# A change to a kernel

A Trainium2 kernel in raw Bass. Each change is traced through the code before it is run; then its result is given, and at the end why.

## The inputs

From the reference program:

~~~python
D_MODEL = 1024
BATCH = 1
SEQ = 256
DEPTH = 2
HEAD_DIM = 64
NA_HEADS = 8
GQA_Q_HEADS = 8
GQA_KV_HEADS = 2
GRID_W = 64
NA_WIN_ROWS = 8
NA_WIN_COLS = 16
SWA_WINDOW = 128
SWA_BLOCK = 128
ROPE_THETA = 10000.0
PEER_HEADS = 8
PEER_N_KEYS = 128
PEER_N_EXPERTS = PEER_N_KEYS * PEER_N_KEYS
PEER_TOPK = 16
PEER_KEY_DIM = 256
PEER_CHUNK = 128
N_BRANCH = 2
EPS = 1e-6
NA_WIDTH = NA_HEADS * HEAD_DIM
GQA_Q_WIDTH = GQA_Q_HEADS * HEAD_DIM
GQA_KV_WIDTH = GQA_KV_HEADS * HEAD_DIM
IN_SPLITS = (NA_WIDTH, 2 * NA_WIDTH, 3 * NA_WIDTH,
             3 * NA_WIDTH + GQA_Q_WIDTH,
             3 * NA_WIDTH + GQA_Q_WIDTH + GQA_KV_WIDTH,
             3 * NA_WIDTH + GQA_Q_WIDTH + 2 * GQA_KV_WIDTH)
IN_COLS = IN_SPLITS[-1] + N_BRANCH * D_MODEL
CTX_LEN = 256
D_MIX = D_MODEL
W_ATTN = D_MIX // 4
W_FOURIER = D_MIX // 4
W_CONV = D_MIX // 4
W_POOL = D_MIX // 4
N_Q_HEADS = W_ATTN // HEAD_DIM
N_KV_HEADS = 2
Q_PER_KV = N_Q_HEADS // N_KV_HEADS
N_FOURIER_HEADS = 4
def setup_inputs(seed=0):
    out = dict(first_inputs(seed))
    for name, value in second_inputs(seed + 1).items():
        if name != "x":
            out[name + "_2"] = value
    return out
def setup_inputs(seed=0):
    import zlib
    import numpy as np
    out = dict(_drawn_inputs(seed))
    spreads = {}
    factors = {'norm_mix': 6.101,
     'gate_bias': 8.0,
     'qk_norm': 7.759,
     'na_rpb': 3.153,
     'swa_sink': 8.0,
     'norm_ffn': 5.435,
     'g_norm1_2': 5.109,
     'g_norm2_2': 10.591,
     'q_norm_g_2': 8.0,
     'k_norm_g_2': 8.0,
     'conv_dw_b_2': 55.588,
     'conv_ln_g_2': 64.0,
     'conv_ln_b_2': 64.0,
     'pool_scale_2': 7.326}
    for name, (base, spread) in spreads.items():
        noise = np.random.default_rng([zlib.crc32(name.encode()), seed]).standard_normal(out[name].shape)
        drawn = base * np.exp(spread * noise) if base else spread * noise
        out[name] = __import__('jax').numpy.asarray(drawn.astype(out[name].dtype))
    for name, factor in factors.items():
        out[name] = (out[name] * factor).astype(out[name].dtype)
    return out
~~~

## The kernel

This version passes the check below. Parts that the changes do not touch are left out, as marked.

~~~python
import math
from contextlib import ExitStack
import numpy as np
import concourse.bass as bass
from concourse import mybir
FP32 = mybir.dt.float32
U32 = mybir.dt.uint32
ALU = mybir.AluOpType
ACT = mybir.ActivationFunctionType
AX = mybir.AxisListType
P = 128
D = 1024
KD = D // P
T = 256
TT = T // P
DEPTH = 2
EPS = 1e-6
HD = 64
NA_HEADS = 8
GQA_HEADS = 8
GRID_W = 64
GRID_H = T // GRID_W
WIN_ROWS, WIN_COLS = 8, 16
SWA_WINDOW = 128
THETA = 10000.0
KEYS = 128
TOPK = 16
PEER_HEADS = 8
HALVES = 2 * PEER_HEADS
CONV = 31
CONV_PAD = CONV // 2
POOL_WINDOWS = (2, 4, 8, 16)
D_FF = 2816
KF = D_FF // P
N_MOD = 6 * KD
# ... lines 36 to 42 stand in the diff
TM_WIDE = WIDE
MOD_PAD = P // WIDE
MOD_ROUNDS = N_MOD // (WIDE * WIDE)
MOD_STEPS = MOD_ROUNDS * KD
MOD_FIRST, MOD_NORM = (1, 2), (2, 2)
MOD_UNITS = [[u for u in range(N_GATE) if l == 0 or u != 8] for l in range(DEPTH)]
MOD_TURN, MOD_MERGE, MOD_QUERY = 1, 1, 3
MOD_AHEAD = 2
GQA_ORDER = [h for pair in zip(range(4), range(4, 8)) for h in pair]
ATT2_ORDER = [0, 2, 1, 3]
def columns(parts):
    at, out = 0, {}
    for name, n in parts:
        out[name] = (at, n)
        at += n
    return out, at
C1, C1_N = columns([
    ("ones_d", P), ("head_mean", P), ("rot1", P), ("ident", P), ("iota16", TOPK), ("eps", 1), ("cond", 2 * KD)]
    + [(f"{n}{l}", w) for l in range(DEPTH) for n, w in (
        ("b_mod", N_MOD), ("g_mix", KD), ("g_ffn", KD), ("g_qk", 4), ("gate_bias", N_GATE), ("sink", GQA_HEADS),
        ("sub_keys", 2 * KEYS))]
    + [("cos1", 2 * T), ("sin1", 2 * T), ("swa_mask", 2 * T), ("na_mask", 2 * T)])
C1_FIXED = C1["cos1"][0]
C2, C2_N = columns([(f"{n}{l}", w) for l in range(DEPTH) for n, w in (
    ("g1", KD), ("g2", KD), ("g_q", 1), ("g_k", 1), ("dw_w", 2 * CONV), ("dw_b", 2),
    ("ln_g", 2), ("ln_b", 2), ("pool_scale", 2))] + [
    ("ones_c", P), ("dft_d", 2 * P), ("dft_n", 2 * TT * T), ("pool", len(POOL_WINDOWS) * TT * T),
    ("rot2", P), ("cos2", 2 * T), ("sin2", 2 * T)])
C2_VECTORS = C2["ones_c"][0]
C2_CONTEXT = C2["rot2"][0]
KEPT_QUERIES = (1, 2, 3, 4)
TILES_MIX1 = (N_MOD * KD + (N_QK1 + N_V1 + N_GATE) * KD + 2 * KD * 4 + KD * KD
              + (HALVES - 2 * len(KEPT_QUERIES)) * KD)
TILES_MIX2 = (N_FM2 + TM_WIDE) * KD + 4 + 2 + 4 + KD * KD
TILES_FFN2 = 2 * KF * KD + KD * KF
TILES_CONTEXT = (TILES_MIX2, TILES_FFN2 + 2 * KD)
TILES_L2 = (N_FM2 + TM_WIDE) * KD + 4 + 4 + 2 + KD * KD + 2 * KF * KD + KD * KF
def blocks(tiles):
    return -(-tiles // BT)
ENDS = [sum(blocks(TILES_MIX1 + TILES_CONTEXT[m]) for m in range(l + 1)) for l in range(DEPTH)]
N_BLOCKS = -(-sum(blocks(TILES_MIX1 + TILES_CONTEXT[l]) + blocks(TILES_L2) for l in range(DEPTH)) // RING) * RING
# ... lines 84 to 90 stand in the diff
Y_AT = 4
UP_AT = 8
SIDE_AT = 2
DIAGS = 8
CONTEXT_AT = (8, 4)
FFN_AT, FFO_AT = 18, 84
def beside(l, n):
    q, last = divmod(n, GROUP)
    beat = q - CONTEXT_AT[1]
    if l == 0 or last != GROUP - 1 or q % TILE_GROUPS < 2 * Y_AT:
        return False
    return FFO_AT <= beat < FFO_AT + 2 * KD or FFN_AT <= beat < FFO_AT and q % 2 == 1
def last_beside(l, t):
    return max(n for n in range(t * SLOTS, (t + 1) * SLOTS) if beside(l, n))
ON_PE = [[n for n in range(PICKS) if not beside(l, n)] for l in range(DEPTH)]
PLACE = [{n: p for p, n in enumerate(ON_PE[l])} for l in range(DEPTH)]
CONTEXT_FM = (5, 6, 7, 8, 0, 1, 2, 3, 4)
CONTEXT_UNITS = 8
TOKEN_FM = (5, 6, 7, 8, 0, 1, 2, 3, 4)
NORMS_AFTER = 8
TAPS_FIRST = 22
TAPS_BEFORE = {4: 3, 5: 4, 6: 4, 7: 4, 8: 3}
TAPS_THEN = 10
TAPS_LAST = 3
MIX_BEFORE = ("dft", "dft", "pool")
OUT_BESIDE = 4
OUT_BEFORE_PW, OUT_AFTER_PW = {("G1", 2): (2, 3), ("G0", 3): (6,), ("G1", 3): (7,)}, ((0, 1), (4, 5))
MIX_BETWEEN = {("G0", 0): ("dft",), ("G1", 0): ("pool",), ("G0", 1): ("mean",), ("G1", 1): ("four", "four"), ("G0", 2): ("var",),
               ("G1", 2): ("plin", "plin")}
PAIRS_AHEAD = 2
PROBS = 2 * (PAIRS_AHEAD + 1)
def context_items(l):
    beats = {}
    def put(beat, name, n=1):
        beats.setdefault(beat, []).extend([name] * n)
    if l == 0:
        put(2, "cnorm")
        for i in range(N_FM2):
            put(14 + 2 * i, "cfm")
        for j in range(3):
            put(27 + 2 * j, "chn")
        for t in range(TT):
            put(34 + 3 * t, "ctm")
        for u in range(CONTEXT_UNITS):
            put(38 + 3 * u, "cS")
            put(47 + 3 * u, "cT")
            put(51 + 3 * u, "cO")
        for beat, name in ((61, "cmean"), (64, "cdft"), (67, "cdft"), (70, "cpool"), (73, "cdft"), (74, "cpool"),
                           (77, "cfour"), (78, "cfour"), (79, "cplin"), (80, "cplin"), (81, "cvar"),
                           (89, "cpw"), (90, "cpw")):
            put(beat, name)
        for n in range(KD):
            put(94 + 2 * n, "cout")
    else:
        put(2, "cfnorm")
        for j in range(KF):
            put(FFN_AT + 3 * j, "cffn")
            put(FFN_AT + 3 * j + 1, "cffn")
        for n in range(KD):
            put(FFO_AT + 2 * n, "cffo")
        for beat, name in ((107, "cknorm"), (116, "ckey"), (117, "cval"), (120, "ckn")):
            put(beat, name)
    return beats
HEADS_FIRST = 4
LATE_PIECE = 3
def late_query(h):
    return (2 * KD * (h - HEADS_FIRST + 1) - 1) // LATE_PIECE
LATE_COPY = {late_query(h) + 1: h for h in range(HEADS_FIRST, PEER_HEADS)}
LATE_SCORE = {late_query(h) + 2: h for h in range(HEADS_FIRST, PEER_HEADS)}
LATE_END = max(LATE_SCORE)
# ... lines 161 to 167 stand in the diff
        nonlocal at
        table.setdefault(name, []).extend(range(at, at + n))
        at += n
    def attention(name, units, beside=None, layer=None):
        for kind, p in attention_order(units // 2)[PAIRS_AHEAD if beside else 0:]:
            if layer is not None:
                for between in MIX_BETWEEN.get((kind, p), ()):
                    add(f"{between}{layer}")
            if kind in "TO" or kind == "S" and beside:
                add(name + kind, 2)
            elif beside:
                add(beside)
    for l in range(DEPTH):
        for name, n in (("norm", 1), ("qk", 2), ("headnorm", 1), ("qk", 1), ("headnorm", 1), ("qk", 1), ("headnorm", 1),
                        ("qk", 1), ("headnorm", 1), ("qk", 1), ("headnorm", 1), ("attS", 2), ("qk", 1), ("headnorm", 2),
                        ("val", TT), ("attS", 2), ("rot", 2), ("val", 1), ("rot", 1)):
            add("att%dS" % l if name == "attS" else f"{name}{l}", n)
        attention(f"att{l}", N_GATE, f"gate{l}")
        add(f"branch{l}", 8)
        for name, n in (("out", 4), ("fnorm", 1)):
            add(f"{name}{l}", n)
        for name in QUERY_ORDER:
            add(f"{name}{l}")
        context = context_items(l)
        for q in range(GROUPS):
            if q in LATE_SCORE:
                add(f"score{l}")
            if q + 1 in LATE_COPY:
                add(f"query{l}")
            if q == ROWS_AT:
                add(f"rows{l}", 2)
            if q == TILE_GROUPS + UP_AT // GROUP:
                add(f"ytr{l}", 2)
            for name in context.get(q - CONTEXT_AT[l], ()):
                add(name)
        add(f"ytr{l}", 2)
    for l in range(DEPTH):
        for name, n in (("fm", 1), ("norm2_", 1), ("fm", NORMS_AFTER - 1), ("hn2_", 3), ("fm", N_FM2 - NORMS_AFTER),
                        ("tm", TT), ("rot2_", 2)):
            add(f"{name}{l}", n)
        for name in MIX_BEFORE:
            add(f"{name}{l}")
        attention(f"attx{l}", 8, layer=l)
        for name, n in (("pw", 2), ("out2_", KD - OUT_BESIDE), ("ffn", 1), ("fnorm2_", 1),
                        ("ffn", 2 * KF - 1), ("ffo", 8)):
            add(f"{name}{l}", n)
    return table
def attention_order(pairs):
    steps = [("S", p) for p in range(PAIRS_AHEAD)]
    for p in range(pairs):
        steps.append(("G0", p))
        steps.append(("T", p))
        if p + PAIRS_AHEAD < pairs:
            steps.append(("S", p + PAIRS_AHEAD))
        steps.append(("G1", p))
        steps.append(("O", p))
    return steps
ITEMS = item_table()
def program(nc, stream, consts1, consts2, x_in, ctx_in, na_bias, experts, out):
    ctx = ExitStack()
    with ctx:
        def sb(name, shape, dt=FP32):
            return ctx.enter_context(nc.sbuf_tensor(name, shape, dt))
        ring = sb("ring", [P, RING, BT, P])
        x1 = sb("x1", [P, KD, T])
        h1 = sb("h1", [P, KD, T])
        c1 = sb("c1", [P, C1_FIXED])
        lent = sb("lent", [P, C1_N - C1_FIXED])
        xc = sb("xc", [P, KD, T])
        key_c = sb("key_c", [P, DEPTH, T])
        val_c = sb("val_c", [P, DEPTH, TT, P])
        small = sb("small", [P, 4 * 512])
        mx = sb("mx", [P, PROBS, 2])
        neg_mx = sb("neg_mx", [P, PROBS, 2])
        total = sb("total", [P, PROBS, 2])
        sink_e = sb("sink_e", [P, PROBS, 2])
        arena = sb("arena", [P, ARENA])
        work = [ctx.enter_context(nc.psum_tensor(f"work{b}", [P, 512], FP32)) for b in range(4)]
        sc_t = sb("sc_t", [P, KD, MOD_PAD])
        mod_row = sb("mod_row", [P, 2, 512])
# ... lines 248 to 252 left out
        def carve(*shape):
# ... lines 254 to 256 left out
            assert used[0] <= ARENA, used[0]
# ... lines 258 to 282 left out
        rows = carve(ROWS, 2 * D)
# ... lines 284 to 300 left out
        expert = carve(PICKS).bitcast(U32)
        expd = carve(PICKS)
        ssum = carve(HEADS)
        gate = carve(PICKS)
        dot = carve(PICKS)
        gel = carve(PICKS)
# ... lines 307 to 406 left out
        block_full = [sem(f"block_full{s}") for s in range(RING)]
        block_free = [sem(f"block_free{s}") for s in range(RING)]
        rows_full = [sem(f"rows_full{s}") for s in range(ROWS)]
        rows_free = [sem(f"rows_free{s}") for s in range(ROWS)]
# ... lines 411 to 469 left out
        def _(sp):
            sp.dma_start(x1[:, :, :], x_in.rearrange("k p t -> p k t")).then_inc(sem("x_loaded"), 16)
            sp.wait_ge(sem("x_loaded"), 16)
            for s in range(RING):
                sp.dma_start(ring[:, s, :, :].rearrange("p a b -> p (a b)"), stream[s, :, :])\
                  .then_inc(block_full[s], 16)
            with sp.Fori(1, N_BLOCKS // RING) as i:
                for s in range(RING):
                    sp.wait_ge(block_free[s], i)
                    sp.dma_start(ring[:, s, :, :].rearrange("p a b -> p (a b)"),
                                 stream[bass.ds(i * RING + s, 1), :, :].rearrange("a p n -> p (a n)"))\
# ... lines 481 to 485 left out
        def _(pool):
# ... lines 487 to 489 left out
            for l in range(DEPTH):
# ... lines 491 to 514 left out
                for n in range(PICKS):
# ... lines 516 to 519 left out
                    if n == (LATE_END + 1) * GROUP + ROWS:
# ... lines 521 to 525 left out
                    m = l * PICKS + n
                    if m >= ROWS:
                        pool.wait_ge(rows_free[m % ROWS], m // ROWS)
                    pool.indirect_dma_start(rows[:, m % ROWS, :], None, experts[l],
                                            bass.IndirectOffsetOnAxis(ap=expert[:, n:n + 1], axis=0))\
                        .then_inc(rows_full[m % ROWS], 16)
                pool.wait_ge(bank_full, ITEMS["cout" if l == 0 else "cffo"][KD - 1] + 1)
                m = (l + 1) * PICKS - 1
                if l:
                    pool.dma_start(c2[:, 0:C2_VECTORS], consts2[:, 0:C2_VECTORS]).then_inc(sem("c2_loaded"), 16)
                    pool.wait_ge(rows_full[m % ROWS], 16 * (m // ROWS + 1))
# ... lines 537 to 553 left out
        def _(pe):
# ... lines 555 to 563 left out
            def tile():
                b, j = divmod(at[0], BT)
                if j == 0:
                    pe.wait_ge(block_full[b % RING], 16 * (b // RING + 1))
                at[0] += 1
                return ring[:, b % RING, j, :]
            def read(n=1):
                for end in range(at[0] - n + 1, at[0] + 1):
                    if end % BT == 0:
                        b = end // BT - 1
                        late = any(last - RING <= b < last for last in ENDS)
                        (kept if late else owed).append(block_free[b % RING])
            def tiles(n):
                b, j = divmod(at[0], BT)
                assert j + n <= BT
                if j == 0:
                    pe.wait_ge(block_full[b % RING], 16 * (b // RING + 1))
                at[0] += n
                return ring[:, b % RING, j:j + n, :].rearrange("p a b -> p (a b)")
# ... lines 583 to 619 left out
            def sum_of_part(name, part):
                b = bank(name)
                pe.wait_ge(sem("sq_part"), part)
                for i in range(2):
                    mm(b[:, 0:T], k1("ones_d"), sq_part[:, i * T:(i + 1) * T], i == 0, False)
# ... lines 625 to 686 left out
            for l in range(DEPTH):
# ... lines 688 to 712 left out
                sum_of_part(f"norm{l}", 2 * l + 1)
# ... lines 714 to 716 left out
                def head_sums(j):
                    w = 2 * T if j < 6 else T
                    b = bank(f"headnorm{l}", j)
                    pe.wait_ge(sem("sq_head"), 7 * l + j + 1)
                    mm(b[:, 0:w], k1("head_mean"), sq1[:, j, 0:w], inc=bank_full)
                def scores_of(p):
                    pe.wait_ge(sem(f"qk_normed{l}"), 4)
                    score_pair(f"att{l}", units, p)
                def rotate(j):
                    w = 2 * T if j < 2 else T
                    b = bank(f"rot{l}", j)
                    pe.wait_ge(sem(f"qk_normed{l}"), 5 + j)
                    src = qk1[:, 8 + 2 * j:10 + 2 * j, :].rearrange("p a b -> p (a b)")
                    mm(b[:, 0:w], k1("rot1"), src[:, 0:w], inc=bank_full)
                def behind_pair(j):
                    if j:
                        head_sums(j - 1)
                    if j == 5:
                        scores_of(0)
                pairs(f"qk{l}", N_QK1, KD, lambda k: h1[:, k, :], first=f"h_mix{l}", after=behind_pair)
                head_sums(6)
                wide = [bank(f"val{l}", t) for t in range(TT)]
                for k in range(KD):
                    w = tiles(WIDE)
                    for t in range(TT):
                        mm(wide[t][:, :], h1[:, k, t * P:(t + 1) * P], w, k == 0, k == KD - 1,
                           inc=bank_full if k == KD - 1 else None)
                    read(WIDE)
                scores_of(1)
                rotate(0)
                rotate(1)
                b = bank(f"val{l}", TT)
                ws = [tile() for _ in range(KD)]
                for t in range(TT):
                    for k in range(KD):
                        mm(b[:, t * P:(t + 1) * P], h1[:, k, t * P:(t + 1) * P], ws[k], k == 0, k == KD - 1,
                           inc=bank_full if (t == TT - 1 and k == KD - 1) else None)
                read(KD)
                rotate(2)
                attention(f"att{l}", units, prob, prob_t, (f"rotated{l}", 3, f"val{l}", TT),
                          f"gate{l}", mod_beside)
                mod_steps(MOD_TURN)
                copied(pe, f"att{l}O", 15)
                for j in range(4):
                    for half in range(2):
                        b = bank(f"branch{l}", 2 * j + half)
                        for a in range(2):
                            group(b[:, a * T:(a + 1) * T], 4, lambda k: o1[:, 4 * half + k, :], a == 1)
                    if j == 0:
                        mod_turn(0)
                mod_steps(MOD_MERGE)
                mod_turn(1)
                pe.wait_ge(sem("merged"), 4 * (l + 1))
                pairs(f"out{l}", KD, KD, lambda k: merged[:, k, :])
                sk = k1("sub_keys", l)
                def query(h):
                    b = bank(f"query{l}", h - 1)
                    pe.wait_ge(sem(f"query{h}_loaded"), 16 * (l + 1))
                    for half in range(2):
                        for k in range(KD):
                            if h == 1 and half == 0:
                                pe.wait_ge(sem("h_ffn_pool"), l * KD + k + 1)
                            mm(b[:, half * T:(half + 1) * T], kept_tile(h, half, k), h1[:, k, :], k == 0, k == KD - 1,
                               inc=bank_full if (half == 1 and k == KD - 1) else None)
                def score(h):
                    b = bank(f"score{l}", h - 1)
                    copied(pe, f"query{l}", h - 1)
                    for t in range(TT):
                        for half in range(2):
                            i = 2 * t + half
                            mm(b[:, i * KEYS:(i + 1) * KEYS], qp[:, 2 * h + half, t * P:(t + 1) * P],
                               sk[:, half * KEYS:(half + 1) * KEYS], inc=bank_full if i == 3 else None)
                def first_rows():
                    pe.wait_ge(sem("mod_set"), MOD_ROUNDS * (l + 1))
                    for k in range(KD):
                        transpose_to(tok[0][:, k, :], h1[:, k, 0:P], k1("ident"), sem("tok") if k == KD - 1 else None)
                def second_rows():
                    for a in range(2):
                        b = bank(f"rows{l}", a)
                        for i in range(4):
# ... lines 797 to 803 stand in the diff
                    at_diag = PLACE[l][n]
                    pe.wait_ge(sem(f"weighed{l}"), n + 1)
                    pe.wait_ge(rows_full[s], 16 * ((l * PICKS + n) // ROWS + 1))
                    half_done = sem("half_summed") if n == PICKS - 1 else None
                    for a in range(2):
                        mm(y_acc[t][:, a * 512:(a + 1) * 512], diag[:, at_diag % DIAGS, :], up[:, s, a * 512:(a + 1) * 512],
                           j == 0, j == SLOTS - 1 and (l == 0 or t == TT - 1), inc=rows_free[s] if a else half_done)
                def late_queries():
                    for h in range(HEADS_FIRST, PEER_HEADS):
                        b = bank(f"query{l}", h - 1)
                        held = h in KEPT_QUERIES
                        if held:
                            pe.wait_ge(sem(f"query{h}_loaded"), 16 * (l + 1))
                        for half in range(2):
                            for k in range(KD):
                                w = kept_tile(h, half, k) if held else tile()
                                mm(b[:, half * T:(half + 1) * T], w, h1[:, k, :], k == 0, k == KD - 1,
                                   inc=bank_full if (half == 1 and k == KD - 1) else None)
# ... lines 822 to 827 stand in the diff
                first_block = at[0] // BT
# ... lines 829 to 835 stand in the diff
                            if half == 0:
                                pe.wait_ge(sem("gx"), l * KD + k + 1)
                            mm(b[:, half * P:(half + 1) * P], ws[half * KD + k], gx[:, k, 0:P],
                               k == 0, k == KD - 1, inc=bank_full if (half == 1 and k == KD - 1) else None)
                        if half == 0:
                            sum_of_last(f"fnorm{l}", f"sq_ffn{l}")
                def first_query():
                    b = bank(f"q0_{l}", 1)
                    for half in range(2):
                        for k in range(KD):
                            mm(b[:, half * P:(half + 1) * P], ws[half * KD + k], gx[:, k, P:2 * P],
                               k == 0, k == KD - 1, inc=bank_full if (half == 1 and k == KD - 1) else None)
                def first_score(t):
                    b = bank(f"s0_{l}", t)
                    copied(pe, f"q0_{l}", t)
                    if t:
                        pe.wait_ge(sem("q0_scaled"), l + 1)
                    for half in range(2):
                        mm(b[:, half * KEYS:(half + 1) * KEYS], qp[:, half, t * P:(t + 1) * P],
                           sk[:, half * KEYS:(half + 1) * KEYS], inc=bank_full if half else None)
                first_query_raw()
                at[0] = ahead
                mod_steps(1)
                first_score(0)
                mod_steps(MOD_AHEAD - 1)
                at[0] = behind
                mod_steps(MOD_QUERY - MOD_AHEAD)
                assert mod_at[0] == MOD_STEPS
                first_query()
                owed.append(block_free[first_block % RING])
                mod_turn(2)
                query(1)
                first_score(1)
                first_rows()
                for h in range(2, HEADS_FIRST):
                    query(h)
                    score(h - 1)
                score(HEADS_FIRST - 1)
                late = late_queries()
                def add_side(t):
                    m = l * PICKS + last_beside(l, t)
                    pe.wait_ge(rows_free[m % ROWS], m // ROWS + 1)
                    for a in range(2):
                        mm(y_acc[t][:, a * 512:(a + 1) * 512], k1("ident"), y_side[:, a * 512:(a + 1) * 512],
                           False, t < TT - 1, inc=sem(f"summed{l}") if a else None)
                def add_up(t, a):
                    b = bank(f"ytr{l}", 2 * t + a)
                    pe.wait_ge(sem(f"y_row{l}"), 2 * t + a + 1)
                    if t == TT - 1 and a == 0:
                        owed.append(kept.pop(0))
                    for i in range(4):
                        transpose_to(b[:, i * P:(i + 1) * P], y_row[:, (4 * a + i) * P:(4 * a + i + 1) * P],
                                     k1("ident"), bank_full if i == 3 else owed.pop(0) if owed else None)
                def context_mixers():
                    kc = lambda name: k2(name, view=c2_c)
                    for beat in range(94 + 2 * KD):
                        i, odd = divmod(beat - 14, 2)
                        unit, phase = divmod(beat - 38, 3)
                        if beat == 2:
                            square_sum("cnorm", "sq_c", k1("ones_d"), lambda k: h_c[:, k, :], KD, T, 2)
                        elif 0 <= i < N_FM2 and not odd:
                            group(bank("cfm", i)[:, 0:T], KD, lambda k: h_c[:, k, :], True, ("h_c", 1) if i == 0 else None)
                        elif beat in (27, 29, 31):
                            j = (beat - 27) // 2
                            b = bank("chn", j)
                            pe.wait_ge(sem("sq_head_c"), j + 1)
                            mm(b[:, 0:T], k1("head_mean"), sq_c[:, j, :], inc=bank_full)
                        elif beat in (34, 37):
                            t = (beat - 34) // 3
                            b = bank("ctm", t)
                            if t == 0:
                                ws = [tiles(TM_WIDE) for _ in range(KD)]
                            for k in range(KD):
                                mm(b[:, 0:N_TM2 * P], h_c[:, k, t * P:(t + 1) * P], ws[k][:, 0:N_TM2 * P],
                                   k == 0, k == KD - 1, inc=bank_full if k == KD - 1 else None)
                            if t:
                                read(KD * TM_WIDE)
                        elif 38 <= beat < 75 and phase == 0 and unit < CONTEXT_UNITS + 3:
                            if unit >= 3:
                                u = unit - 3
# ... lines 916 to 1026 left out
                for t in range(TT):
                    if t:
                        pe.wait_ge(sem(f"dotted{l}"), TILE_GROUPS)
                    for j in range(SLOTS):
# ... lines 1031 to 1036 left out
                        if l and n == PICKS - 2 * GROUP:
# ... lines 1038 to 1197 left out
            at_end = N_BLOCKS // RING * 16
            for s in range(RING):
                pe.wait_ge(block_full[s], at_end)
        @block.scalar
        def _(act):
# ... lines 1203 to 1247 left out
            for l in range(DEPTH):
# ... lines 1249 to 1295 left out
                b = A.full(f"fnorm{l}")
                A.free(f(rnorm_f, b[:, 0:T], ACT.Sqrt, bias=k1("eps")), f"fnorm{l}")
# ... lines 1298 to 1317 left out
                def weigh_slots(ns):
                    c = slice(ns[0], ns[-1] + 1)
                    A.step(f(gel[:, c], dot[:, c], ACT.Gelu))
                    for n in ns:
# ... lines 1322 to 1326 left out
                        if place >= DIAGS:
                            m = l * PICKS + ON_PE[l][place - DIAGS]
                            act.wait_ge(rows_free[m % ROWS], m // ROWS + 1)
# ... lines 1330 to 1478 left out
                def sums_out(t, a):
                    m = l * PICKS + (t + 1) * SLOTS - 1
# ... lines 1481 to 1484 left out
                    elif l == 0 or t == TT - 1:
                        act.wait_ge(rows_free[m % ROWS], m // ROWS + 1)
# ... lines 1487 to 1619 left out
        def _(dve):
# ... lines 1621 to 1673 left out
            for l in range(DEPTH):
# ... lines 1675 to 1755 left out
                copied(dve, f"fnorm{l}", 0)
# ... lines 1757 to 1842 left out
                def dots(q):
# ... lines 1844 to 1849 left out
                    for n in range(q * GROUP, (q + 1) * GROUP):
                        m = l * PICKS + n
                        V.need(f"rows_full{m % ROWS}", 16 * (m // ROWS + 1))
                        row = down[:, m % ROWS, :].rearrange("p (k t) -> p k t", t=P)
# ... lines 1854 to 1857 left out
                def add_beside(n):
                    t, j = divmod(n, SLOTS)
                    m = l * PICKS + n
                    V.need(f"weighed{l}", n + 1)
                    V.need(f"rows_full{m % ROWS}", 16 * (m // ROWS + 1))
                    if not any(beside(l, m) for m in range(t * SLOTS, n)):
                        if t:
                            V.full(f"ytr{l}", 2 * t - 1)
                        ins = v.tensor_scalar(y_side, up[:, m % ROWS, :], gel[:, n:n + 1], None, ALU.mult)
                    else:
                        ins = stt(y_side, up[:, m % ROWS, :], gel[:, n:n + 1], y_side, ALU.mult, ALU.add)
                    ins.then_inc(rows_free[m % ROWS], 1)
                    V.need(f"rows_free{m % ROWS}", m // ROWS + 1)
# ... lines 1871 to 2359 left out
~~~

## The check

Each version is built for the chip and then run in the instruction-level simulator with its race detector on. The run must end, and the outputs must be finite and agree with the reference within bounds. A version can fail by a data race, a semaphore race, a deadlock, NaN or inf, wrong values, a read of memory that it has not written, or a refusal by the build. The simulator fills memory that was never written with NaN and refuses most reads of bytes that still belong to an earlier tile.

## Change 1, to the kernel above

~~~diff
--- before.py
+++ after.py
@@ -36,7 +36,7 @@
 SCALE = HD ** -0.5
 MASKED = -1e30
 BT = 16
-RING = 4
+RING = 3
 N_QK1, N_V1, N_GATE = 13, 5, 2 * KD
 N_FM2, N_TM2 = 9, 3
 WIDE = 4
@@ -84,7 +84,7 @@
 SLOTS = PEER_HEADS * TOPK
 PICKS = TT * SLOTS
 HEADS = TT * PEER_HEADS
-ROWS = 8
+ROWS = 9
 GROUP = 2
 GROUPS = PICKS // GROUP
 TILE_GROUPS = SLOTS // GROUP
@@ -161,7 +161,7 @@
 ROWS_AT = late_query(PEER_HEADS - 1)
 RANKED = (0, 3)
 QUERY_ORDER = ["q0_", "s0_", "q0_", "query", "s0_"] + ["query", "score"] * (HEADS_FIRST - 2) + ["score"]
-ARENA = 30960
+ARENA = 33008
 def item_table():
     at, table = 0, {}
     def add(name, n=1):
@@ -797,7 +797,7 @@
                             transpose_to(b[:, i * P:(i + 1) * P], h1[:, 4 * a + i, P:2 * P], k1("ident"),
                                          bank_full if i == 3 else None)
                 def slot(n):
-                    if PICKS - 4 <= n < PICKS - 1:
+                    if PICKS - RING <= n < PICKS - 1:
                         owed.append(kept.pop(0))
                     t, j = divmod(n, SLOTS)
                     s = (l * PICKS + n) % ROWS
@@ -822,6 +822,7 @@
                                 if not held:
                                     read()
                                 yield
+                sum_of_part(f"fnorm{l}", 2 * l + 2)
                 ahead = at[0]
                 assert ahead % BT == 0 and WIDE * WIDE == BT == 2 * KD
                 at[0] += MOD_AHEAD * BT
@@ -829,7 +830,6 @@
                 ws = [tile() for _ in range(2 * KD)]
                 behind = at[0]
                 def first_query_raw():
-                    sum_of_part(f"fnorm{l}", 2 * l + 2)
                     b = bank(f"q0_{l}", 0)
                     for half in range(2):
                         for k in range(KD):
~~~

### Trace

1. Hunks in order.
 - `RING` 4→3: `ring`, `block_full`, `block_free`, `N_BLOCKS`, the `late` test, the `Fori` count, `at_end`.
 - `ROWS` 8→9: `rows`, `rows_full`, `rows_free`, every `m % ROWS`, and the Pool test `n == (LATE_END + 1) * GROUP + ROWS`.
 - `ARENA` 30960→33008.
 - `slot(n)`: kept frees are taken for `PICKS - RING <= n`.
 - `sum_of_part(f"fnorm{l}", 2 * l + 2)` moves ahead of `ws = [tile() ...]`.

2. Space. A ring slot is 16·128·4 = 8192 bytes per partition; a row slot is 2048·4 = 8192. `ARENA` grows by 2048 words = 8192. SBUF use is unchanged, and the carve assertion gets exactly the added room. Two block semaphores go and two row semaphores come. Closed.

3. Block counts. `TILES_MIX1` = 384+272+64+64+64 = 848. The context parts are 178 and 544; `TILES_L2` = 706. Blocks: 65 + 87 + 45 + 45 = 242, rounded to 243 (before, 244). `ENDS` = [65, 152]. SP preloads 0..2, then i = 1..80 loads 3..242. `at_end` = 81·16 = 1296, matching 81 loads per slot. The padding block 242 waits for block 239's free; the old last block 243 waited for that same block. Closed.

4. Do the kept frees balance? Layer 0 keeps 62, 63, 64; layer 1 keeps 149, 150, 151. `slot` pops at n = 253 and 254, and `add_up` pops once at t = 1, a = 0: three. The old code had four and 3 + 1. Block 64 holds only two tiles and its closing line is left out; the old four pops require it to be in the list. No context tile is needed after these blocks: layer 0's last `cout` is beat 108, q = 116, and layer 1's `cval` is q = 121, both before n = 253. Closed on the printed lines.

5. Does the early fetch of the first query block deadlock? Let a = `ahead // BT`. `ws` waits for block a+2, whose slot was held by a−1 with three slots (by a−2 with four). `pairs(f"out{l}")` has just finished a−1, so its free can still be in `owed`. A `pe.wait_ge` on `block_full` before any further matmul would then never end. The moved `sum_of_part` issues two `mm` calls without `inc` ahead of that wait. The body of `mm` is left out, but `slot` and `add_up` show owed increments riding on instructions without their own, so the free of a−1 goes out. Its `sq_part` wait previously followed only tile waits, with no intervening PE instruction, so it needs nothing newly delayed. `bank` order stays fnorm, then q0. Closed.

6. Following blocks. After the raw query, `mod_steps(1)` reads a, and a+1 follows. With `at[0] = behind`, block a+3 takes a's slot. The free of a can ride on `first_score(0)` or the second mod step. Block a+2 stays until `owed.append(block_free[first_block % RING])`; a+3 does not need its slot. Closed.

7. Does anything hold more than three blocks? `ctm` takes all `ws` at t = 0 and reads at t = 1. Late queries end at q = 21 and `cfm` starts at q = 22, so context begins at tile 848, block 53. Nine units use 72 tiles, ending at 57 with j = 8. The 32 `ctm` tiles span blocks 57, 58 and 59: exactly three slots. Block 59 needs block 56's slot; 56 ended with unit 7 and its free rides on a matmul of the next `slot`. No tile is consumed at beats 35 or 36. It fits with none spare. `val` reads progressively, and its last eight tiles span at most two blocks.

8. Nine row slots. Gather m waits `rows_free[m % 9] >= m // 9`. Last m = 511: slot 7, full value 16·57. For m = 9 the wait is one increment from m = 0; for m = 256 it is slot 4, value 28, after m = 247. Odd `beside` picks now share slots with PE picks, so both DVE and PE increment one semaphore. Could either meet the other's wait? Use m+9 cannot be gathered until use m's increment, and both consumers wait `rows_full` first, so the increments are serial. Closed.

9. The Pool test moves from n = 56 to 57. Previously n = 55 had waited for row 47; now n = 56 waits for row 47. That is again the last pick of group 23 = `LATE_END`. The guarded body is left out. Aliases of the moved arena carves are also left out.

10. Nothing printed fails. The riskiest access is the `ws` wait on a+2, closed by the moved `sum_of_part`; the three-block `ctm` hold is next. The forecast is a pass, with residual risk in unseen arena overlays and tile holds in the second mixers.

Verdict before the run: it passes the check (chance of passing: 80 in 100).

### Result

The version passed the check.

## Why change 1 passed

A near version deadlocked:

~~~text
DeadlockException: Deadlock detected!
simulate(): machine quiescent with 7 timeline(s) still parked — deadlock:
  Core 0: SP waits for PE, PE waits for SP.
  The program has branches, so an instruction said to be still to come may never run.
  Core 0: SP is stuck at I-20607 (FusedRegOps, just before kernel.py:479): block_free0 (Sem103) is 15 and must be >= 16. PE I-3245 (Matmult, kernel.py:558) would add 1, but comes 1 instruction after I-3244, where PE is stuck; 65 more instructions would add to it.
[cut]
~~~

From that version to this one:

~~~diff
--- before.py
+++ after.py
@@ -823,4 +823,5 @@
                                     read()
                                 yield
+                sum_of_part(f"fnorm{l}", 2 * l + 2)
                 ahead = at[0]
                 assert ahead % BT == 0 and WIDE * WIDE == BT == 2 * KD
@@ -830,5 +831,4 @@
                 behind = at[0]
                 def first_query_raw():
-                    sum_of_part(f"fnorm{l}", 2 * l + 2)
                     b = bank(f"q0_{l}", 0)
                     for half in range(2):
~~~

With three ring slots, `ahead` in layer 0 is tile 848 − 48 late − 16 first-query − 48 mod = 736, so a = 46. `at[0] += MOD_AHEAD * BT` makes `ws = [tile() ...]` wait for block 48, in slot 0. That load needs `block_free0` ≥ 16, the sixteenth free on the slot, which belongs to block 45, the last block before `ahead`.

In the near version PE waits for block 48 before issuing another matmul. The message shows this: SP stands at `block_free0` "is 15 and must be >= 16", and the missing increment sits on a Matmult "1 instruction after I-3244, where PE is stuck". The free of block 45 was thus still owed, to ride on a later matmul.

The moved `sum_of_part(f"fnorm{l}", 2 * l + 2)` issues two matmuls without their own `inc` before the tile wait, so one can carry that free. The body of `mm` is not printed, but the message pins the owed increment to a Matmult. The deciding rule comes from the code and the message: a free that rides on a later matmul must be issued before PE waits for the block that reuses the slot. With four slots block 48 would reuse block 44's slot, so block 45's free was not needed.

The trace in hindsight. Step 5 decided it and named the exact cycle, the free of a−1 stuck behind the wait for a+2; the near message confirms a = 46 and that the increment was owed. Recounted and right: 242 blocks padded to 243, `ENDS` = [65, 152], three pops per layer, blocks 57 to 59 for `ctm`, 16·57 for m = 511. Step 8's "now share slots with PE picks" is misleading as a novelty: with eight rows the odd slots already served both kinds of pick; its serial argument stands. Steps 5 and 6 rested on the unprinted `mm` and `mod_steps`, step 9 on left-out carves and the guarded body, step 10 on the second mixers. The pass settles those doubts for this simulator run; a chip run is not run.

To carry over. When a ring loses a slot, find each place where a tile wait jumps ahead in the stream, and check that the free it needs has already been issued, not left owed to a matmul behind the wait.
